# A change to a kernel

A Trainium2 kernel in raw Bass. Each change is traced through the code before it is run; then its result is given, and at the end why.

## The inputs

From the reference program:

~~~python
D_MODEL = 1024
BATCH = 1
SEQ = 256
DEPTH = 1
RET_HEADS = 8
RET_DK = 64
RET_DV = 128
DN_HEADS = 8
DN_DK = 128
DN_DV = 128
CHUNK = 128
SHORT_CONV = 4
FFN_CONV = 3
D_FF = 2816
ROPE_BASE = 10000.0
EPS = 1e-6
GN_EPS = 1e-5
RET_QK = RET_HEADS * RET_DK
RET_V = RET_HEADS * RET_DV
DN_QK = DN_HEADS * DN_DK
DN_V = DN_HEADS * DN_DV
SPLITS = (RET_QK, RET_QK, RET_V, RET_V, DN_QK, DN_QK, DN_V, DN_V, DN_HEADS, DN_HEADS, D_MODEL, D_MODEL)
D_IN = sum(SPLITS)
DN_CONV_CH = 2 * DN_QK + DN_V
DEPTH_2 = 2
N_META = 16
N_MIXERS = 2
EXPAND = 2
D_INNER = EXPAND * D_MODEL
RMS_EPS = 1e-6
N_RWKV_LAYERS = (DEPTH_2 + 1) // 2
N_MLA_LAYERS = DEPTH_2 // 2
RWKV_HEAD = 64
RWKV_HEADS = D_INNER // RWKV_HEAD
DECAY_LORA = 64
AAA_LORA = 64
RWKV_WIDTHS = (D_INNER, D_INNER, D_INNER, D_INNER, DECAY_LORA, AAA_LORA)
N_LERP = len(RWKV_WIDTHS)
RWKV_IN = sum(RWKV_WIDTHS)
GN_EPS_2 = 64e-5
MLA_HEADS = 16
QK_NOPE = 128
QK_ROPE = 64
V_HEAD = 128
Q_LORA = 512
KV_LORA = 256
Q_BLOCK = 128
def setup_inputs(seed=0):
    out = dict(first_inputs(seed))
    for name, value in second_inputs(seed + 1).items():
        if name != "x":
            out[name + "_2"] = value
    return out
def setup_inputs(seed=0):
    import zlib
    import numpy as np
    out = dict(_drawn_inputs(seed))
    spreads = {}
    factors = {'ffn_conv_b': 3.617,
     'rwkv_k_k_2': 3.21,
     'rwkv_ln_w_2': 2.977,
     'mla_q_norm_2': 5.043,
     'mla_kv_norm_2': 3.786,
     'rwkv_ln_b_2': 3.705}
    for name, (base, spread) in spreads.items():
        noise = np.random.default_rng([zlib.crc32(name.encode()), seed]).standard_normal(out[name].shape)
        drawn = base * np.exp(spread * noise) if base else spread * noise
        out[name] = __import__('jax').numpy.asarray(drawn.astype(out[name].dtype))
    for name, factor in factors.items():
        out[name] = (out[name] * factor).astype(out[name].dtype)
    return out
~~~

## The kernel

This version passes the check below. Parts that the changes do not touch are left out, as marked.

~~~python
from contextlib import ExitStack
import numpy as np
import concourse.bass as bass
from concourse import mybir
F32 = mybir.dt.float32
F32R = mybir.dt.float32r
ALU = mybir.AluOpType
ACT = mybir.ActivationFunctionType
AX_X = mybir.AxisListType.X
P = 128
D = 1024
DT = D // P
T1 = 256
# ... lines 14 to 16 left out
CH = 128
# ... lines 18 to 21 left out
PAIRS = RH // 2
RCH = [(0, META), (META, CH), (META + CH, CH)]
INNER = 2048
IT = INNER // P
AH = 16
LEVELS = 7
EPS = 1e-6
GN_EPS = 1e-5
# ... lines 30 to 43 stand in the diff
RW_G, RW_WLO = 3 * INNER, 4 * INNER
MLA_CKV, MLA_ROPE, MLA_G = 512, 768, 832
def weight_order():
    def tile(w, k, m, off=0):
# ... lines 48 to 89 left out
FILL = {"start": 1, "bonus": 1, "grams": 4, "gram0": 4, "first": 4}
for _l in range(1, LEVELS):
    FILL.update({f"y{_l}": 2, f"delta{_l}": 2 if _l <= 4 else 1})
# ... lines 93 to 98 left out
    names = list(FILL)
    n = RW_AHEAD + sum(RW_OUTS) * p + sum(FILL[x] for x in names[:names.index(slot) + 1])
    return min(n, sum(RW_OUTS) * PAIRS)
# ... lines 102 to 107 stand in the diff
    DN_FILL.update({f"y{_l}": 0 if _l == 4 else 2, f"delta{_l}": 1 if _l == 6 else 2})
DN_FILL.update({"wv": 1, "s": 1, "v1": 1})
assert sum(DN_FILL.values()) == DN_BLOCKS, sum(DN_FILL.values())
def dn_fill_end(g, slot):
    names = list(DN_FILL)
    return DN_BLOCKS * g + sum(DN_FILL[x] for x in names[:names.index(slot) + 1])
RET_FILL = {}
# ... lines 115 to 124 stand in the diff
    return sum(RET_FILL[x] for x in names[:names.index(slot) + 1])
NBLOCKS = len(weight_order())
NCHUNKS = -(-NBLOCKS // CB)
VECTORS = [("g_mix", 8), ("ret_norm_g", 8), ("dn_conv_w", 96), ("dn_norm_g", 1), ("g_ffn", 8),
# ... lines 129 to 131 left out
           ("mla_kv_norm_2", 2), ("a_log", 1), ("dt_bias", 1)]
VOFF, _at = {}, 0
for _name, _n in VECTORS:
    VOFF[_name] = _at
    _at += _n
# ... lines 137 to 199 left out
def build(nc, xT, metaT, wstream, vecs, consts, decays, wdbda, wlora, outT):
    ctx = ExitStack()
    with ctx:
# ... lines 203 to 205 left out
        def S(name):
            if name not in sems:
                sems[name] = ctx.enter_context(nc.semaphore(name))
            return sems[name]
# ... lines 210 to 216 left out
        sd = sb("sd", [P, T2])
# ... lines 218 to 220 left out
        def part(name, shape, dtype=F32R):
# ... lines 222 to 242 left out
        def area(at, *dims):
            n = int(np.prod(dims))
            assert at + n <= ARENA, (at, n)
            v = arena[:, at:at + n]
            if len(dims) == 2:
                v = v.rearrange("p (a b) -> p a b", a=dims[0])
            elif len(dims) == 3:
                v = v.rearrange("p (a b c) -> p a b c", a=dims[0], b=dims[1])
            elif len(dims) == 4:
                v = v.rearrange("p (a b c d) -> p a b c d", a=dims[0], b=dims[1], c=dims[2])
            taken[0] = at + n
            return v
        raw = area(0, 24, T1 + 3)
        dz, gr, gd = area(0, 8, T1), area(2048, 8, T1), area(4096, 8, T1)
        conv = area(6216, 24, T1)
        qkraw = area(taken[0], 8, T1)
        ro = qkraw
# ... lines 260 to 262 left out
        rgate = area(taken[0], 8, T1)
        assert taken[0] == AT_SCORES
        sT = area(taken[0], 2, 384)
        rn2 = area(taken[0], 512)
        sq2 = area(taken[0], 512)
        wdb = area(taken[0] + 8 * T1, 8, 16)
# ... lines 269 to 275 stand in the diff
        ATd = area(taken[0], 4, P)
        attn = area(taken[0], 4, P)
        Td = area(taken[0], 2, P)
# ... lines 279 to 283 left out
        rn2b = area(26712, 512)
# ... lines 285 to 359 left out
        bank = [ctx.enter_context(nc.psum_tensor(f"bank{i}", [P, 512], F32)) for i in range(8)]
        def C(name, n=P, rows_=P):
            return con[0:rows_, COFF[name]:COFF[name] + n]
        def V(name, t, rows_=P):
            return vec[0:rows_, VOFF[name] + t:VOFF[name] + t + 1]
        def eps_col(i):
            return con[:, COFF["eps"] + i:COFF["eps"] + i + 1]
# ... lines 367 to 390 left out
        first_units = len(unit_start)
# ... lines 392 to 415 left out
        def split_lo(engine, ops, i, signal):
            whole, hi, lo, c = unit(i)
            engine.wait_ge(loaded[c % SLOTS], 16 * (c // SLOTS + 1))
            engine.wait_ge(S("w_hi_ready"), i + 1)
            ops.tensor_tensor(lo, whole, hi.bitcast(F32), ALU.subtract).then_inc(S(signal), 1)
        @block.sync
        def _(sp):
            sp.dma_start(h[:, :, META:], xT).then_inc(S("x_loaded"), 16)
            first = COFF["mean128"]
            sp.dma_start(con[:, 0:first], consts[:, 0:first]).then_inc(S("con_first"), 16)
            sp.dma_start(vec[:, :], vecs).then_inc(S("vec_loaded"), 16)
            for c in range(NCHUNKS):
                before = (c - SLOTS) * CB
                if before in unit_at:
                    sp.wait_ge(S("w_lo_even"), unit_at[before] // 2 + 1)
                    sp.wait_ge(S("w_lo_odd"), unit_at[before] // 2 + 1)
                elif c >= SLOTS:
# ... lines 433 to 440 stand in the diff
            for half in range(2):
                sp.wait_ge(S("h_tile"), 32 + 4 * (half + 1))
                sp.dma_start(outT[:, 4 * half:4 * half + 4, :], h[:, 4 * half:4 * half + 4, META:]).then_inc(S("out_stored"), 16)
            sp.wait_ge(S("out_stored"), 32)
        @block.tensor
        def _(pe):
# ... lines 447 to 449 left out
            def weights(width=1):
                b = blk[0]
                c = b // CB
                if c > seen[0]:
                    seen[0] = c
                    pe.wait_ge(loaded[c % SLOTS], 16 * (c // SLOTS + 1))
# ... lines 456 to 458 left out
            def free_bank():
                if pn[0] >= 2:
                    pe.wait_ge(S("proj_taken"), pn[0] - 1)
# ... lines 462 to 464 left out
            def project(rhs, kt, T, signal=None, base=0):
# ... lines 466 to 470 left out
                ins.then_inc(S("proj_done"), 1)
            def project_split(x_hi, x_lo, kt, signal=None, base=0, T=T1):
# ... lines 473 to 487 left out
                ins.then_inc(S("proj_done"), 1)
            def project_tokens(lhs, kt, spans):
                b0 = blk[0]
                for t, (a, n) in enumerate(spans):
# ... lines 492 to 495 left out
                    ins.then_inc(S("proj_done"), 1)
# ... lines 497 to 531 left out
            ins.then_inc(S("dbda_done"), 1)
# ... lines 533 to 545 left out
            def ret_fill(slot):
                while ret_filled[0] < ret_fill_end(slot):
# ... lines 548 to 551 left out
                    if k == DT - 1:
                        ins.then_inc(S("proj_done"), 1)
                    ret_filled[0] += 1
            ret_scores(0)
            for hd in range(H1):
# ... lines 557 to 562 left out
                o = bank[5 + hd % 2]
                nc.tensor.matmul(o[:, 0:256], vtok[:, 0, hd * P:(hd + 1) * P], sT[:, hd % 2, 0:256], start=True, stop=False)
                nc.tensor.matmul(o[:, 128:256], vtok[:, 1, hd * P:(hd + 1) * P], sT[:, hd % 2, 256:384], start=False, stop=True)\
                    .then_inc(S("ret_out"), 1)
# ... lines 567 to 579 stand in the diff
                ins = nc.tensor.matmul(bank[3][:, 8 * j:8 * j + 8], rows[0:8, r, c * CH:(c + 1) * CH], C("ident", 8, 8),
                                       start=True, stop=True)
            ins.then_inc(S("cols_done"), 1)
            ret_fill("cols")
            pe.wait_ge(S("cols_taken"), 1)
            for n in range(8):
                pe.wait_ge(S("l2_sq"), n + 1)
                nc.tensor.matmul(bank[3][:, :], C("ones"), sq2, start=True, stop=True).then_inc(S("l2_sum"), 1)
# ... lines 588 to 590 left out
            def dn_fill(upto):
                while dn_filled[0] < upto:
# ... lines 593 to 599 left out
                    if k == DT - 1:
                        ins.then_inc(S("proj_done"), 1)
# ... lines 602 to 614 left out
            def dn_grams(g):
                for m, hd, t in dn_tiles(g):
                    nc.tensor.matmul(bank[5][:, m * P:(m + 1) * P], conv[:, hd, t], conv[:, 8 + hd, t], start=True, stop=True)
                for m, hd, t in dn_tiles(g):
                    nc.tensor.transpose(bank[6][:, m * P:(m + 1) * P], conv[:, 16 + hd, t], C("ident"))
                for m, hd, t in dn_tiles(g):
                    ins = nc.tensor.transpose(bank[7][:, m * P:(m + 1) * P], conv[:, hd, t], C("ident"))
                ins.then_inc(S("dn_grams"), 1)
            pe.wait_ge(S("l2_done"), 8)
            pe.wait_ge(S("cols_taken"), 1)
            dn_begin(0)
# ... lines 626 to 632 stand in the diff
                dn_fill(dn_fill_end(g, "first"))
                for l in range(1, LEVELS):
                    pe.wait_ge(S("dn_step"), 7 * g + l)
# ... lines 636 to 638 left out
                    for i in range(2):
                        ins = nc.tensor.transpose(bank[3][:, i * P:(i + 1) * P], U[:, 0, 2 * i:2 * i + 2, :].rearrange("p a b -> p (a b)"),
                                                  C("ident"))
# ... lines 642 to 689 left out
                nc.tensor.matmul(bank[6][:, :], C("mean128"), sq2, start=True, stop=True).then_inc(S("dn_var"), 1)
# ... lines 691 to 712 left out
            ins.then_inc(S("proj_done"), 1)
            filled = [0]
            current = [None]
            def fill(upto):
                while filled[0] < upto:
# ... lines 718 to 740 left out
                    if k == RW_OUTS[j] - 1:
                        ins.then_inc(S("proj_done"), 1)
# ... lines 743 to 745 left out
            def fill_out(n):
                for t, k, ends in out_blocks[outs_filled[0]:outs_filled[0] + n]:
                    if t < 2 and k == 0:
                        pe.wait_ge(S("proj_taken"), pn[0] - 1 + t)
# ... lines 750 to 752 left out
                    if ends:
                        ins.then_inc(S("proj_done"), 1)
# ... lines 755 to 819 left out
            def center(p):
                pe.wait_ge(S("rw_ys"), p + 1)
                nc.tensor.matmul(bank[5][:, 0:T2], C("center64"), ys, start=True, stop=True).then_inc(S("rw_centered"), 1)
            def variance(p):
                pe.wait_ge(S("rw_sq"), p + 1)
                nc.tensor.matmul(bank[6][:, 0:T2], C("mean64"), sqr, start=True, stop=True).then_inc(S("rw_var"), 1)
            pe.wait_ge(S("proj_taken"), pn[0])
# ... lines 827 to 911 left out
            pe.wait_ge(S("proj_taken"), pn[0] + 1)
# ... lines 913 to 929 left out
            nc.tensor.matmul(bank[3][:, 0:T2], C("perm"), kr[:, 0, :], start=True, stop=True).then_inc(S("kr_swapped"), 1)
# ... lines 931 to 936 left out
            def project_q(hd):
                if hd % 2 == 0:
                    project_split(cqn_hi, cqn_lo, 4, T=T2)
                    raw = pn[0]
                project_split(cqn_hi, cqn_lo, 4, T=T2)
                if hd % 2 == 0:
                    pe.wait_ge(S("proj_taken"), raw)
# ... lines 944 to 948 left out
            def scores(hd):
# ... lines 950 to 952 left out
                pe.wait_ge(S("proj_taken"), in_ready[hd])
# ... lines 954 to 1003 left out
        def _(act):
            taken_n = [0]
            parts_done = [0]
            chain = [0]
            def link(ins):
                chain[0] += 1
                ins.then_inc(S("act_chain"), 1)
                act.wait_ge(S("act_chain"), chain[0])
            def take(out, func=ACT.Copy, rows_=slice(0, P), n=T1, **kw):
                i = taken_n[0]
                taken_n[0] += 1
                act.wait_ge(S("proj_done"), i + 1 + parts_done[0])
                nc.scalar.activation(out, bank[i % 2][rows_, 0:n], func, **kw).then_inc(S("proj_taken"), 1)
            norm_n = [0]
            def norm_square(src, slot, T):
                nc.scalar.activation(sq[:, slot, 0:T], src, ACT.Square).then_inc(S("norm_sq"), 1)
# ... lines 1020 to 1031 left out
            def split_hi(upto):
                while split[0] < min(upto, len(unit_start)):
                    i = split[0]
                    split[0] += 1
                    whole, hi, _, c = unit(i)
                    act.wait_ge(loaded[c % SLOTS], 16 * (c // SLOTS + 1))
                    if i >= HALVES:
                        act.wait_ge(*unit_used(i - HALVES))
                    nc.scalar.activation(hi, whole, ACT.Copy).then_inc(S("w_hi_ready"), 1)
# ... lines 1041 to 1050 left out
            def take_and_square(out, slot, b=None):
# ... lines 1052 to 1055 left out
                act.wait_ge(S("proj_done"), i + 1 + parts_done[0])
                norm_square(b[:, 0:T2], slot, T2)
                nc.scalar.activation(out, b[:, 0:T2], ACT.Copy).then_inc(S("proj_taken"), 1)
# ... lines 1059 to 1062 left out
            split_hi(1)
            for t in range(DT):
                act.wait_ge(S("u_tile"), t + 1)
                nc.scalar.activation(in_hi[:, t, :], u[:, t, 0:T1], ACT.Copy).then_inc(S("u_hi_ready"), 1)
            split_hi(HALVES)
            act.wait_ge(S("vec_loaded"), 16)
            act.wait_ge(S("con_loaded"), 16)
# ... lines 1070 to 1098 stand in the diff
                    b = ret_took[0]
                    take((dz, gr)[b // 8][:, b % 8, :])
                    ret_took[0] += 1
            for hd in range(H1):
# ... lines 1103 to 1123 stand in the diff
                    ret_take("cols")
# ... lines 1125 to 1132 stand in the diff
                        .then_inc(S("l2_sq"), 1)
                else:
                    act.wait_ge(S("proj_taken"), taken_n[0])
                    nc.scalar.activation(dz, dz, ACT.Silu).then_inc(S("dz_ready"), 1)
                ret_take(f"l{n}")
            dn_took = [0]
            def dn_take(upto):
                while (dn_took[0] + 1) * DT <= upto:
                    b = dn_took[0]
                    take((gd, u)[b // 8][:, b % 8, 0:T1])
                    dn_took[0] += 1
            def dn_root(g):
                act.wait_ge(S("dn_var"), g + 1)
                nc.scalar.activation(rn2, bank[6][:, :], ACT.Sqrt, bias=eps_col(0)).then_inc(S("dn_sd"), 1)
            def dn_tokens(g):
                act.wait_ge(S("dn_grams"), g + 1)
                for i in range(2):
                    hd = 2 * g + i
                    for c in range(2):
                        m = 2 * i + c
                        nc.scalar.activation(vb[:, m, :], bank[6][:, m * P:(m + 1) * P], ACT.Copy, scale=cols[:, 8 * c + hd:8 * c + hd + 1])
                    nc.scalar.activation(kdec[:, i, :], bank[7][:, 2 * i * P:(2 * i + 1) * P], ACT.Copy, scale=cols[:, 32 + hd:33 + hd])
                    ins = nc.scalar.activation(kbg[:, i, :], bank[7][:, (2 * i + 1) * P:(2 * i + 2) * P], ACT.Copy,
                                               scale=cols[:, 40 + hd:41 + hd])
# ... lines 1157 to 1160 left out
            act.wait_ge(S("cols_taken"), 1)
            for g in range(4):
                act.wait_ge(S("dn_diff"), g + 1)
# ... lines 1164 to 1170 stand in the diff
                act.wait_ge(S("dn_turned"), g + 1)
                link(nc.scalar.activation(A2d, bank[2][:, :].rearrange("p (a b) -> p a b", a=4), ACT.Copy))
                dn_pack(g, 1)
                dn_take(dn_fill_end(g, "first"))
# ... lines 1175 to 1198 left out
                nc.scalar.activation(sq2, bank[5][:, :], ACT.Square).then_inc(S("dn_o_sq"), 1)
            dn_root(3)
            nc.scalar.activation(gr, gr, ACT.Sigmoid)
            nc.scalar.activation(gd, gd, ACT.Sigmoid).then_inc(S("gates_ready"), 1)
# ... lines 1203 to 1210 left out
            def up_silu(m):
                act.wait_ge(S("upc_ready"), m + 1)
                nc.scalar.activation(prod[:, m, :], upc[:, 2 * (m % 2), :], ACT.Silu).then_inc(S("up_silu"), 1)
# ... lines 1214 to 1227 left out
            act.wait_ge(S("proj_done"), taken_n[0] + 1 + parts_done[0])
# ... lines 1229 to 1232 left out
            nc.scalar.activation(lo[64:128, 1, :], bank[i % 2][64:128, 0:T2], ACT.Copy).then_inc(S("proj_taken"), 1)
            took = [0]
            def take_rwkv(q, j):
# ... lines 1236 to 1240 left out
                if j == R_K:
                    take(gin[:, q % 2, 2, :], n=T2)
                    act.wait_ge(S("proj_taken"), taken_n[0])
                    nc.scalar.activation(kk2, gin[:, q % 2, 2, :], ACT.Square, scale=V("rwkv_k_k_2", q)).then_inc(S("rw_kk2"), 1)
# ... lines 1245 to 1257 left out
                else:
                    i = taken_n[0]
                    taken_n[0] += 1
                    act.wait_ge(S("proj_done"), i + 1 + parts_done[0])
# ... lines 1262 to 1264 left out
                    nc.scalar.activation(gtanh, bank[i % 2][:, 0:T2], ACT.Tanh, scale=0.5).then_inc(S("proj_taken"), 1)
# ... lines 1266 to 1269 left out
            def exponentials(q):
# ... lines 1271 to 1274 left out
                nc.scalar.activation(Wp, dd, ACT.Exp, scale=-DECAY_C).then_inc(S("rw_w"), 1)
# ... lines 1276 to 1290 left out
            def square(p):
# ... lines 1292 to 1294 left out
                nc.scalar.activation(sqr, bank[5][:, 0:T2], ACT.Square).then_inc(S("rw_sq"), 1)
            def deviation(p):
# ... lines 1297 to 1299 left out
                nc.scalar.activation(sdn, bank[6][:, 0:T2], ACT.Sqrt, bias=eps_col(2)).then_inc(S("rw_sd"), 1)
# ... lines 1301 to 1413 left out
            def take_k_gate(hd):
# ... lines 1415 to 1421 left out
                act.wait_ge(S("proj_done"), i + 1 + parts_done[0])
# ... lines 1423 to 1425 left out
                nc.scalar.activation(atanh, bank[i % 2][:, 0:T2], ACT.Tanh, scale=0.5).then_inc(S("proj_taken"), 1)
# ... lines 1427 to 1451 left out
        def _(dve):
            chain = [0]
            V_ = nc.vector
            def link(ins):
                chain[0] += 1
                ins.then_inc(S("dve_chain"), 1)
                dve.wait_ge(S("dve_chain"), chain[0])
# ... lines 1459 to 1469 left out
            V_.memset(raw[:, :, 0:3], 0.0).then_inc(S("raw_zeroed"), 1)
# ... lines 1471 to 1474 left out
            def split_even(upto):
                while 2 * evens[0] < min(upto, len(unit_start)):
                    split_lo(dve, V_, 2 * evens[0], "w_lo_even")
                    evens[0] += 1
            split_even(1)
            for t in range(DT):
                dve.wait_ge(S("u_tile"), t + 1)
                dve.wait_ge(S("u_hi_ready"), t + 1)
                V_.tensor_tensor(in_lo[:, t, :], u[:, t, 0:T1], in_hi[:, t, :].bitcast(F32), ALU.subtract).then_inc(S("u_lo_ready"), 1)
            dve.wait_ge(S("con_loaded"), 16)
            split_even(8 + 2)
            dve.wait_ge(S("swapped"), 1)
            cosb, sinb = C("cos", T1), C("sin", T1)
            link(V_.tensor_tensor(qk, qkraw, over(cosb, 8), ALU.mult))
            for g in range(4):
                ins = V_.tensor_tensor(qkraw[:, 2 * g:2 * g + 2, :], bank[3 + g][:, :].rearrange("p (a b) -> p a b", a=2),
# ... lines 1491 to 1548 stand in the diff
                    n = 4 * s + g
                    dve.wait_ge(S("l2_sd"), n + 1)
                    rn = (rn2, rn2b)[n % 2]
                    link(V_.reciprocal(rn, rn))
                    cc = conv[:, 8 * s + 2 * g:8 * s + 2 * g + 2, :]
                    V_.scalar_tensor_tensor(out=cc, in0=cc, scalar=sc, in1=rn.rearrange("p (a b) -> p a b", a=2),
                                            op0=ALU.mult, op1=ALU.mult).then_inc(S("l2_done"), 1)
            dve.wait_ge(S("cols_taken"), 1)
            idd = over(C("ident"), 4)
            def dn_inverse(g, quarter):
# ... lines 1559 to 1561 left out
                V_.reciprocal(rn2[:, t], rn2[:, t]).then_inc(S("dn_inv"), 1)
            def dn_scale(g, i):
                dve.wait_ge(S("dn_inv"), 4 * g + 4)
                V_.scalar_tensor_tensor(out=conv[:, 16 + 2 * g + i, :], in0=bank[5][:, i * T1:(i + 1) * T1], scalar=V("dn_norm_g", 0),
                                        in1=rn2[:, i * T1:(i + 1) * T1], op0=ALU.mult, op1=ALU.mult).then_inc(S("dn_out"), 1)
            def dn_gate(g):
# ... lines 1568 to 1570 left out
                z = conv[:, 16 + 2 * g:18 + 2 * g, :]
                V_.tensor_tensor(z, z, dz[:, 2 * g:2 * g + 2, :], ALU.mult).then_inc(S("dn_gated"), 1)
            for g in range(4):
                dve.wait_ge(S("dn_bcast"), g + 1)
                if g >= 1:
                    dve.wait_ge(S("dn_e_ready"), g)
                for i in range(2):
                    hd = 2 * g + i
                    for c in range(2):
# ... lines 1580 to 1586 stand in the diff
                V_.tensor_tensor(ATd, bank[4][:, :].rearrange("p (a b) -> p a b", a=4), Ea, ALU.mult).then_inc(S("dn_A"), 1)
                dve.wait_ge(S("dn_A"), g + 1)
                link(V_.tensor_tensor(Ea, ATd, over(C("pair"), 4), ALU.mult))
                V_.tensor_tensor(first_halves(Upd[1]), by_bit1(Ea), by_bit1(over(C("ident"), 4)), ALU.add).then_inc(S("dn_step"), 1)
                for l in range(1, LEVELS):
# ... lines 1592 to 1596 left out
                    elif g >= 1 and l == 3:
                        dn_scale(g - 1, 0)
                    elif g >= 1 and l == 4:
                        dn_gate(g - 1)
                    elif l == 5:
# ... lines 1602 to 1608 stand in the diff
                    if l == LEVELS - 1:
                        ins = V_.tensor_tensor(Ud[:, :, 64:], odd, delta, ALU.subtract)
                    else:
                        ins = V_.tensor_tensor(after(Upd[(l + 1) % 2], l, 1), halves(odd, l), halves(delta, l), ALU.subtract)
# ... lines 1613 to 1615 left out
                    elif g >= 1 and l == 3:
                        dn_scale(g - 1, 1)
                    elif l == 4:
                        link(V_.tensor_tensor(Em, Em, over(C("causal"), 4), ALU.mult))
# ... lines 1620 to 1626 left out
            dve.wait_ge(S("proj_taken"), 68 + 16)
            link(V_.tensor_tensor(gd, gd, sq[:, :, 0:T1], ALU.mult))
            V_.tensor_tensor(gr, gr, gd, ALU.add).then_inc(S("merged"), 1)
            def add_to_h(outs, first, base):
                for b in range(DT):
                    if base:
                        split_even(down_units(b))
                    dve.wait_ge(S("proj_taken"), first + b + 1)
                    V_.tensor_tensor(h[:, b, META:], h[:, b, META:], outs[:, b, :], ALU.add).then_inc(S("h_tile"), 1)
# ... lines 1636 to 1640 left out
            for t in range(DT):
                dve.wait_ge(S("u_tile"), DT + t + 1)
                dve.wait_ge(S("u_hi_ready"), DT + t + 1)
                V_.tensor_tensor(u_lo[:, t, :], u[:, t, 0:T1], u_hi[:, t, :].bitcast(F32), ALU.subtract).then_inc(S("u_lo_ready"), 1)
            V_.memset(up[:, :, 0:2], 0.0).then_inc(S("up_zeroed"), 1)
            for m in range(FT + 1):
                if m < FT:
                    s = 2 * (m % 2)
                    split_even(first_units + 2 * m + 3)
                    dve.wait_ge(S("proj_taken"), 92 + 2 * m + 2)
# ... lines 1651 to 1653 left out
                    for tap in (2, 0, 1):
                        for j in range(2):
                            w = V("ffn_conv_w", tap * 44 + j * FT + m)
                            src, dst = up[:, s + j, tap:tap + T1], upc[:, s + j, :]
# ... lines 1658 to 1677 left out
            V_.tensor_tensor(dx[:, :, 1:], u[:, :, 0:T2 - 1], u[:, :, 1:], ALU.subtract).then_inc(S("dx_ready"), 1)
# ... lines 1679 to 1707 left out
            def feats_sums(q):
                sg = gin[:, q % 2, 0, :]
                dve.wait_ge(S("proj_taken"), p0 + 8 * q + R_A + 1)
# ... lines 1711 to 1716 left out
            def feats_decay(q):
                sg = gin[:, q % 2, 0, :]
                V_.tensor_tensor(fcol[:, q % 3], cs[:, META - 1:META + CH:CH], mids, ALU.add)
                V_.tensor_tensor(dd, cs, sg, ALU.subtract).then_inc(S("rw_cs"), 1)
            def feats_gain(q):
                link(V_.tensor_scalar(kp, gin[:, q % 2, 1, :], 1.0, V("rwkv_k_a_2", q), ALU.subtract, ALU.mult))
            def feats_key(q):
                dve.wait_ge(S("proj_taken"), p0 + 8 * q + R_K + 1)
# ... lines 1725 to 1730 left out
            def feats_bonus(q):
                dve.wait_ge(S("proj_taken"), p0 + 8 * q + R_R + 1)
                V_.scalar_tensor_tensor(out=tk, in0=gin[:, q % 2, 3, :], scalar=V("rwkv_r_k_2", q), in1=kp, op0=ALU.mult, op1=ALU.mult)
            def feats_norm(q, half):
                t = slice(half * T2 // 2, (half + 1) * T2 // 2)
                if half == 0:
                    dve.wait_ge(S("proj_taken"), p0 + 8 * q + R_KK + 1)
# ... lines 1738 to 1755 left out
            for p in range(PAIRS):
# ... lines 1757 to 1780 left out
                dve.wait_ge(S("proj_taken"), p0 + 8 * p + R_BONUS + 1)
                V_.tensor_tensor(bonv[:, p % 3, :], bonv[:, p % 3, :], gin[:, p % 2, 4, :], ALU.mult).then_inc(S("rw_bonus_taken"), 1)
                for l in range(1, LEVELS):
# ... lines 1784 to 1788 left out
                    ahead = p + 1 < PAIRS
                    if l == 1:
                        dve.wait_ge(S("proj_taken"), p0 + 8 * p + R_G + 1)
                        V_.scalar_tensor_tensor(out=gate[:, p % 3, :], in0=gtanh, scalar=1.0, in1=gate[:, p % 3, :],
                                                op0=ALU.add, op1=ALU.mult).then_inc(S("rw_gated"), 1)
# ... lines 1794 to 1837 left out
            def post(layer):
# ... lines 1839 to 1842 left out
                for t in range(DT):
                    if t == 0:
                        dve.wait_ge(S("proj_taken"), (n1, n_all)[layer])
                    link(V_.scalar_tensor_tensor(out=mixed[:, t, :], in0=mixed[:, t, :], scalar=V("norm_post_2", 8 * layer + t),
                                                 in1=rs[:, :], op0=ALU.mult, op1=ALU.mult))
                    V_.tensor_tensor(h[:, t, :], h[:, t, :], mixed[:, t, :], ALU.add).then_inc(S("h_tile"), 1)
# ... lines 1849 to 1860 left out
            V_.tensor_tensor(kr[:, 1, :], kr[:, 1, :], kr[:, 0, :], ALU.add).then_inc(S("kr_ready"), 1)
# ... lines 1862 to 1865 left out
            for full, hi, lo_, tiles in ((ckvn, ckvn_hi, ckvn_lo, 2), (u, u2_hi, u2_lo, DT), (cqn, cqn_hi, cqn_lo, 4)):
                if full is cqn:
                    dve.wait_ge(S("cq_ready"), 4)
                for t in range(tiles):
                    n += 1
                    dve.wait_ge(S("mla_hi"), n)
                    V_.tensor_tensor(lo_[:, t, :], full[:, t, :], hi[:, t, :].bitcast(F32), ALU.subtract).then_inc(S("mla_lo"), 1)
            split_even(ffn_end + HALVES)
            def rotate_q(hd):
# ... lines 1875 to 1878 left out
                V_.tensor_tensor(q[:, 2, :], q[:, 1, :], q[:, 0, :], ALU.add).then_inc(S("qr_ready"), 1)
            def gated(hd):
                g = hin[:, hd % 2, 2, :]
                dve.wait_ge(S("proj_taken"), gate_taken[hd])
                V_.scalar_tensor_tensor(out=g, in0=atanh, scalar=1.0, in1=g, op0=ALU.add, op1=ALU.mult).then_inc(S("at_gated"), 1)
# ... lines 1884 to 1892 left out
            for hd in range(AH):
# ... lines 1894 to 1899 left out
                V_.tensor_tensor(pr2[0:META, pb, :], bank[4][0:META, 0:T2], C("amask2", T2, META), ALU.add).then_inc(S("at_masked"), 1)
# ... lines 1901 to 1920 left out
        def _(pool):
# ... lines 1922 to 1939 left out
            for row, dst in ((2, xs[:, 2]), (3, xs[:, 3])):
# ... lines 1941 to 1944 left out
                nc.gpsimd.tensor_tensor(dst, dst, u[:, :, :], ALU.add).then_inc(S("lerped_pool"), 1)
# ... lines 1946 to 1962 left out
    for hd in range(AH):
# ... lines 1964 to 2003 left out
~~~

## The check

Each version is built for the chip and then run in the instruction-level simulator with its race detector on. The run must end, and the outputs must be finite and agree with the reference within bounds. A version can fail by a data race, a semaphore race, a deadlock, NaN or inf, wrong values, a read of memory that it has not written, or a refusal by the build. The simulator fills memory that was never written with NaN and refuses most reads of bytes that still belong to an earlier tile.

## Change 1, to the kernel above

~~~diff
--- before.py
+++ after.py
@@ -30,14 +30,14 @@
 GN_EPS_2 = 64e-5
 DECAY_C = float(np.exp(-0.5))
 SCALE_A = float(192 ** -0.5)
-ARENA = 33908
+ARENA = 31860
 AT_QK, AT_SCORES, AT_COLS = 14408, 20552, 26104
 MLA_END = 16240
 FFN_END = 2064 + (FT + DT) * T1
 CB = 16
 UB = 8
 HALVES = 3
-SLOTS = 5
+SLOTS = 6
 SPLITS = (512, 512, 1024, 1024, 1024, 1024, 1024, 1024, 8, 8, 1024, 1024)
 OFF = [int(v) for v in np.cumsum((0,) + SPLITS)]
 O_RQ, O_RK, O_RV, O_RG, O_DQ, O_DK, O_DV, O_DZ, O_DB, O_DA, O_GR, O_GD = OFF[:12]
@@ -102,6 +102,7 @@
 def outs_at(n):
     q, r = divmod(n, sum(RW_OUTS))
     return 8 * q + sum(1 for i in range(8) if sum(RW_OUTS[:i + 1]) <= r)
+CONV_FROM = (8, 0, 16)
 DN_BLOCKS = (8 + 8) * DT // 4
 DN_FILL = {"start": 5, "first": 3}
 for _l in range(1, LEVELS):
@@ -115,10 +116,10 @@
 for _h in range(8):
     RET_FILL.update({f"s{_h}": 2, f"o{_h}": 2})
 for _g in range(4):
-    RET_FILL.update({f"c{_g}": 2, f"v{_g}": 3})
+    RET_FILL.update({f"c{_g}": 3, f"v{_g}": 3})
 RET_FILL["cols"] = 4
 for _n in range(8):
-    RET_FILL[f"l{_n}"] = 9
+    RET_FILL[f"l{_n}"] = 8 + _n % 2
 assert sum(RET_FILL.values()) == 16 * DT, sum(RET_FILL.values())
 def ret_fill_end(slot):
     names = list(RET_FILL)
@@ -269,7 +270,9 @@
         rows = area(taken[0], 6, T1)
         cols = area(taken[0], 48)
         assert taken[0] == AT_COLS
-        decay = area(31860, 8, T1)
+        decay_parts = [area(AT_SCORES + HALVES * UB * P, 3, T1), area(AT_COLS + DT * T1 + HALVES * UB * P, 2, T1),
+                       area(AT_SCORES + 768 + 1024, 3, T1)]
+        decay = [part_[:, i, :] for part_ in decay_parts for i in range(part_.shape[1])]
         base = 6216 + 6144 + 2048
         Em = area(base, 4, P)
         Ea = area(taken[0], 4, P)
@@ -433,8 +436,14 @@
                     sp.wait_ge(S("proj_done"), last_reader[c - SLOTS])
                 sp.dma_start(ring[:, (c % SLOTS) * CB * P:(c % SLOTS + 1) * CB * P], wstream[c])\
                   .then_inc(loaded[c % SLOTS], 16)
-                if c == SLOTS:
-                    sp.dma_start(decay, decays.rearrange("p (a b) -> p a b", a=8)).then_inc(S("decay_loaded"), 16)
+                if c in (16, 384 // CB + SLOTS):
+                    by_head = decays.rearrange("p (a b) -> p a b", a=8)
+                    if c == 16:
+                        sp.dma_start(decay_parts[0], by_head[:, 0:3, :]).then_inc(S("decay_loaded"), 16)
+                        sp.dma_start(decay_parts[1], by_head[:, 3:5, :]).then_inc(S("decay_loaded"), 16)
+                    else:
+                        sp.wait_ge(S("proj_done"), 44)
+                        sp.dma_start(decay_parts[2], by_head[:, 5:8, :]).then_inc(S("decay_loaded"), 16)
                 if c == 1:
                     sp.dma_start(con[:, first:], consts[:, first:]).then_inc(S("con_loaded"), 16)
                     sp.dma_start(wdb, wdbda.rearrange("p (a b) -> p a b", a=8)).then_inc(S("wdb_loaded"), 16)
@@ -567,13 +576,15 @@
                 ret_fill(f"o{hd}")
             for g in range(4):
                 pe.wait_ge(S("ret_out_taken"), 2 * g + 2)
-                if g >= 1:
-                    pe.wait_ge(S("ret_normed"), g)
-                nc.tensor.matmul(bank[7][:, :], C("center128"), ro[:, 2 * g:2 * g + 2, :], start=True, stop=True)\
+                if g >= 2:
+                    pe.wait_ge(S("ret_normed"), g - 1)
+                nc.tensor.matmul(bank[5 + 2 * (g % 2)][:, :], C("center128"), ro[:, 2 * g:2 * g + 2, :], start=True, stop=True)\
                     .then_inc(S("ret_centered"), 1)
                 ret_fill(f"c{g}")
                 pe.wait_ge(S("ret_sq"), g + 1)
-                nc.tensor.matmul(bank[2][:, :], C("mean128"), sq2, start=True, stop=True).then_inc(S("ret_var"), 1)
+                if g >= 2:
+                    pe.wait_ge(S("ret_sd"), g - 1)
+                nc.tensor.matmul(bank[2 + 4 * (g % 2)][:, :], C("mean128"), sq2, start=True, stop=True).then_inc(S("ret_var"), 1)
                 ret_fill(f"v{g}")
             pe.wait_ge(S("rows_ready"), 1)
             for j, (r, c) in enumerate(((0, 0), (0, 1), (2, 0), (2, 1), (3, 0), (4, 1))):
@@ -626,7 +637,7 @@
             for g in range(4):
                 dn_fill(dn_fill_end(g, "start"))
                 pe.wait_ge(S("dn_A"), g + 1)
-                pe.wait_ge(S("dn_eg"), g + 1)
+                pe.wait_ge(S("dn_exp"), 2 * g + 2)
                 for m in range(4):
                     ins = nc.tensor.transpose(bank[2][:, m * P:(m + 1) * P], ATd[:, m, :], C("ident"))
                 ins.then_inc(S("dn_turned"), 1)
@@ -1070,29 +1081,41 @@
             for b in range(8):
                 split_hi(b + HALVES)
                 take(qkraw[:, b, :])
-            split_hi(8 + HALVES)
             for g in range(2):
                 for t in range(2):
                     take(vtok[:, t, g * 512:(g + 1) * 512], n=512)
+                if g == 0:
+                    split_hi(8 + HALVES)
+            def take_conv(b):
+                i = taken_n[0]
+                taken_n[0] += 1
+                act.wait_ge(S("proj_done"), i + 1)
+                nc.scalar.activation(raw[:, b, 3:], bank[i % 2][:, 0:T1], ACT.Copy)
+                w = V("dn_conv_w", 72 + CONV_FROM[b // 8] + b % 8)
+                nc.scalar.activation(conv[:, b, :], bank[i % 2][:, 0:T1], ACT.Copy, scale=w).then_inc(S("proj_taken"), 1)
+            def conv_silu(s):
+                act.wait_ge(S("conv_done"), s + 1)
+                nc.scalar.activation(conv[:, 8 * s:8 * s + 8, :], conv[:, 8 * s:8 * s + 8, :], ACT.Silu)\
+                    .then_inc(S("conv_silu"), 1)
             act.wait_ge(S("raw_zeroed"), 1)
             for b in range(24):
                 split_hi(8 + b + HALVES)
-                take(raw[:, b, 3:])
+                take_conv(b)
             for b in range(8):
                 split_hi(min(32 + b + HALVES, first_units))
-                take(rgate[:, b, :], ACT.Silu)
-            act.wait_ge(S("dbda_done"), 1)
-            nc.scalar.activation(rows[0:8, 0, :], bank[2][0:8, 0:T1], ACT.Sigmoid)
-            nc.scalar.activation(rows[0:8, 1, :], bank[2][0:8, T1:2 * T1], ACT.Identity, bias=V("dt_bias", 0, 8))\
-                .then_inc(S("row_y"), 1)
-            act.wait_ge(S("row_abs"), 1)
-            link(nc.scalar.activation(rows[0:8, 5, :], rows[0:8, 5, :], ACT.Exp))
-            nc.scalar.activation(rows[0:8, 5, :], rows[0:8, 5, :], ACT.Ln, bias=1.0)
-            nc.scalar.activation(sd[0:8, 0:1], V("a_log", 0, 8), ACT.Exp).then_inc(S("row_ln"), 1)
-            for s in range(3):
-                act.wait_ge(S("conv_done"), s + 1)
-                nc.scalar.activation(conv[:, 8 * s:8 * s + 8, :], conv[:, 8 * s:8 * s + 8, :], ACT.Silu)\
-                    .then_inc(S("conv_silu"), 1)
+                take(rgate[:, b, :])
+                if b == 0:
+                    act.wait_ge(S("dbda_done"), 1)
+                    nc.scalar.activation(rows[0:8, 0, :], bank[2][0:8, 0:T1], ACT.Sigmoid)
+                    nc.scalar.activation(rows[0:8, 1, :], bank[2][0:8, T1:2 * T1], ACT.Identity, bias=V("dt_bias", 0, 8))\
+                        .then_inc(S("row_y"), 1)
+                elif b == 3:
+                    act.wait_ge(S("row_abs"), 1)
+                    link(nc.scalar.activation(rows[0:8, 5, :], rows[0:8, 5, :], ACT.Exp))
+                    nc.scalar.activation(rows[0:8, 5, :], rows[0:8, 5, :], ACT.Ln, bias=1.0)
+                    nc.scalar.activation(sd[0:8, 0:1], V("a_log", 0, 8), ACT.Exp).then_inc(S("row_ln"), 1)
+                elif b in (5, 6):
+                    conv_silu(b - 5)
             ret_took = [0]
             def ret_take(slot):
                 while (ret_took[0] + 1) * DT <= ret_fill_end(slot):
@@ -1103,21 +1126,26 @@
                 act.wait_ge(S("ret_out"), hd + 1)
                 nc.scalar.activation(ro[:, hd, :], bank[5 + hd % 2][:, 0:T1], ACT.Copy).then_inc(S("ret_out_taken"), 1)
                 ret_take(f"o{hd}")
+                if hd == 2:
+                    act.wait_ge(S("proj_taken"), 44)
+                    nc.scalar.activation(rgate, rgate, ACT.Silu).then_inc(S("conv_silu"), 1)
+                elif hd == 4:
+                    conv_silu(2)
             act.wait_ge(S("rows_g"), 1)
             nc.scalar.activation(rows[0:8, 3, 0:CH], rows[0:8, 3, 0:CH], ACT.Exp)
             nc.scalar.activation(rows[0:8, 4, :], rows[0:8, 2, :], ACT.Exp).then_inc(S("rows_exp"), 1)
             for g in range(4):
                 act.wait_ge(S("ret_centered"), g + 1)
-                nc.scalar.activation(sq2, bank[7][:, :], ACT.Square).then_inc(S("ret_sq"), 1)
+                nc.scalar.activation(sq2, bank[5 + 2 * (g % 2)][:, :], ACT.Square).then_inc(S("ret_sq"), 1)
                 ret_take(f"c{g}")
                 act.wait_ge(S("ret_var"), g + 1)
-                if g >= 1:
-                    act.wait_ge(S("ret_normed"), g)
-                nc.scalar.activation(rn2, bank[2][:, :], ACT.Sqrt, bias=eps_col(1)).then_inc(S("ret_sd"), 1)
+                if g >= 2:
+                    act.wait_ge(S("ret_normed"), g - 1)
+                nc.scalar.activation((rn2, rn2b)[g % 2], bank[2 + 4 * (g % 2)][:, :], ACT.Sqrt, bias=eps_col(1)).then_inc(S("ret_sd"), 1)
                 ret_take(f"v{g}")
             act.wait_ge(S("cols_done"), 1)
             nc.scalar.activation(cols, bank[3][:, 0:48], ACT.Copy).then_inc(S("cols_taken"), 1)
-            act.wait_ge(S("conv_silu"), 3)
+            act.wait_ge(S("conv_silu"), 4)
             for n in range(8):
                 if n == 0:
                     nc.scalar.activation(sq2, conv[:, 0:2, :].rearrange("p a b -> p (a b)"), ACT.Square).then_inc(S("l2_sq"), 1)
@@ -1125,8 +1153,8 @@
                 act.wait_ge(S("l2_sum"), n + 1)
                 if n >= 2:
                     act.wait_ge(S("l2_done"), n - 1)
-                if n == 0:
-                    act.wait_ge(S("ret_normed"), 4)
+                if n < 2:
+                    act.wait_ge(S("ret_normed"), 3 + n)
                 nc.scalar.activation((rn2, rn2b)[n % 2], bank[3][:, :], ACT.Sqrt, bias=eps_col(0)).then_inc(S("l2_sd"), 1)
                 if n < 7:
                     nc.scalar.activation(sq2, conv[:, 2 * n + 2:2 * n + 4, :].rearrange("p a b -> p (a b)"), ACT.Square)\
@@ -1164,7 +1192,7 @@
                 nc.scalar.activation(Em, Em, ACT.Exp).then_inc(S("dn_exp"), 1)
                 for i in range(2):
                     ins = nc.scalar.activation(eg[:, i, :], bank[2][:, i * T1 + P:(i + 1) * T1], ACT.Exp)
-                ins.then_inc(S("dn_eg"), 1)
+                ins.then_inc(S("dn_exp"), 1)
                 if g >= 1:
                     dn_root(g - 1)
                 dn_take(dn_fill_end(g, "start"))
@@ -1491,58 +1519,61 @@
                                        over(sinb, 2), ALU.mult)
             link(ins)
             V_.tensor_tensor(qk, qk, qkraw, ALU.add).then_inc(S("qk_ready"), 1)
-            for s, first in enumerate((8, 0, 16)):
+            def rows_abs():
+                dve.wait_ge(S("row_y"), 1)
+                link(V_.tensor_scalar(rows[0:8, 5, :], rows[0:8, 1, :], -1.0, None, ALU.mult))
+                link(V_.tensor_tensor(rows[0:8, 5, :], rows[0:8, 5, :], rows[0:8, 1, :], ALU.min))
+                V_.tensor_scalar(rows[0:8, 1, :], rows[0:8, 1, :], 0.0, None, ALU.max).then_inc(S("row_abs"), 1)
+            def rows_decay():
+                dve.wait_ge(S("row_ln"), 1)
+                dve.wait_ge(S("row_abs"), 1)
+                link(V_.tensor_tensor(rows[0:8, 1, :], rows[0:8, 1, :], rows[0:8, 5, :], ALU.add))
+                link(V_.tensor_scalar(rows[0:8, 1, :], rows[0:8, 1, :], sd[0:8, 0:1], -1.0, ALU.mult, ALU.mult))
+                link(V_.memset(rows[0:8, 5, :], 1.0))
+                for c in range(2):
+                    t = slice(c * CH, (c + 1) * CH)
+                    ins = V_.tensor_tensor_scan(rows[0:8, 2, t], rows[0:8, 5, t], rows[0:8, 1, t], 0.0, ALU.mult, ALU.add)
+                link(ins)
+                V_.tensor_scalar(rows[0:8, 3, 0:CH], rows[0:8, 2, 0:CH], rows[0:8, 2, CH - 1:CH], -1.0, ALU.subtract, ALU.mult)\
+                    .then_inc(S("rows_g"), 1)
+            for s, first in enumerate(CONV_FROM):
                 ahead = 8 + 8 * (s + 1) + 2
                 split_even(ahead)
                 dve.wait_ge(S("proj_taken"), 12 + 8 * (s + 1))
-                for n, tap in enumerate((3, 0, 1, 2)):
-                    split_even(min(ahead + 2 * n + 2, first_units))
+                for n, tap in enumerate((0, 1, 2)):
+                    split_even(min(ahead + 2 * n + 4, first_units))
                     for b in range(8):
                         w = V("dn_conv_w", tap * 24 + first + b)
                         src, dst = raw[:, 8 * s + b, tap:tap + T1], conv[:, 8 * s + b, :]
-                        if tap == 3:
-                            ins = V_.tensor_scalar(dst, src, w, None, ALU.mult)
-                        else:
-                            ins = V_.scalar_tensor_tensor(out=dst, in0=src, scalar=w, in1=dst, op0=ALU.mult, op1=ALU.add)
+                        ins = V_.scalar_tensor_tensor(out=dst, in0=src, scalar=w, in1=dst, op0=ALU.mult, op1=ALU.add)
                     if tap != 2:
                         link(ins)
+                    if s == 2 and tap == 1:
+                        rows_abs()
                 ins.then_inc(S("conv_done"), 1)
-            dve.wait_ge(S("row_y"), 1)
-            link(V_.tensor_scalar(rows[0:8, 5, :], rows[0:8, 1, :], -1.0, None, ALU.mult))
-            link(V_.tensor_tensor(rows[0:8, 5, :], rows[0:8, 5, :], rows[0:8, 1, :], ALU.min))
-            V_.tensor_scalar(rows[0:8, 1, :], rows[0:8, 1, :], 0.0, None, ALU.max).then_inc(S("row_abs"), 1)
-            dve.wait_ge(S("row_ln"), 1)
-            dve.wait_ge(S("row_abs"), 1)
-            link(V_.tensor_tensor(rows[0:8, 1, :], rows[0:8, 1, :], rows[0:8, 5, :], ALU.add))
-            link(V_.tensor_scalar(rows[0:8, 1, :], rows[0:8, 1, :], sd[0:8, 0:1], -1.0, ALU.mult, ALU.mult))
-            link(V_.memset(rows[0:8, 5, :], 1.0))
-            for c in range(2):
-                t = slice(c * CH, (c + 1) * CH)
-                ins = V_.tensor_tensor_scan(rows[0:8, 2, t], rows[0:8, 5, t], rows[0:8, 1, t], 0.0, ALU.mult, ALU.add)
-            link(ins)
-            V_.tensor_scalar(rows[0:8, 3, 0:CH], rows[0:8, 2, 0:CH], rows[0:8, 2, CH - 1:CH], -1.0, ALU.subtract, ALU.mult)\
-                .then_inc(S("rows_g"), 1)
-            dve.wait_ge(S("decay_loaded"), 16)
+            rows_decay()
             for hd in range(H1):
+                dve.wait_ge(S("decay_loaded"), 32 if hd < 5 else 48)
                 dve.wait_ge(S("ret_scores"), hd + 1)
                 if hd >= 2:
                     dve.wait_ge(S("ret_out"), hd - 1)
-                V_.tensor_tensor(sT[:, hd % 2, 0:256], bank[3 + hd % 2][:, 0:256], decay[:, hd, :], ALU.mult)
-                V_.tensor_tensor(sT[:, hd % 2, 256:384], bank[3 + hd % 2][:, 256:384], decay[:, hd, 0:128], ALU.mult)\
+                V_.tensor_tensor(sT[:, hd % 2, 0:256], bank[3 + hd % 2][:, 0:256], decay[hd], ALU.mult)
+                V_.tensor_tensor(sT[:, hd % 2, 256:384], bank[3 + hd % 2][:, 256:384], decay[hd][:, 0:128], ALU.mult)\
                     .then_inc(S("ret_decayed"), 1)
             dve.wait_ge(S("rows_exp"), 1)
             V_.scalar_tensor_tensor(out=rows[0:8, 4, :], in0=rows[0:8, 4, :], scalar=-1.0, in1=rows[0:8, 0, :],
                                     op0=ALU.mult, op1=ALU.mult).then_inc(S("rows_ready"), 1)
             for g in range(4):
                 dve.wait_ge(S("ret_sd"), g + 1)
-                link(V_.reciprocal(rn2, rn2))
+                rn = (rn2, rn2b)[g % 2]
+                link(V_.reciprocal(rn, rn))
                 for i in range(2):
                     hd = 2 * g + i
-                    ins = V_.scalar_tensor_tensor(out=ro[:, hd, :], in0=bank[7][:, i * T1:(i + 1) * T1], scalar=V("ret_norm_g", hd),
-                                                  in1=rn2[:, i * T1:(i + 1) * T1], op0=ALU.mult, op1=ALU.mult)
+                    ins = V_.scalar_tensor_tensor(out=ro[:, hd, :], in0=bank[5 + 2 * (g % 2)][:, i * T1:(i + 1) * T1],
+                                                  scalar=V("ret_norm_g", hd), in1=rn[:, i * T1:(i + 1) * T1], op0=ALU.mult, op1=ALU.mult)
                 ins.then_inc(S("ret_normed"), 1)
             dve.wait_ge(S("ret_normed"), 4)
-            dve.wait_ge(S("proj_taken"), 44)
+            dve.wait_ge(S("conv_silu"), 3)
             V_.tensor_tensor(ro, ro, rgate, ALU.mult).then_inc(S("ret_gated"), 1)
             for s, sc in ((0, 1.0), (1, float(DN_SCALE))):
                 for g in range(4):
@@ -1580,7 +1611,7 @@
                         ins = V_.tensor_scalar(Em[:, 2 * i + c, :], bank[2][:, i * T1 + c * P:i * T1 + (c + 1) * P],
                                                cols[:, 16 + 8 * c + hd:17 + 8 * c + hd], 0.0, ALU.subtract, ALU.min)
                 ins.then_inc(S("dn_diff"), 1)
-                dve.wait_ge(S("dn_exp"), g + 1)
+                dve.wait_ge(S("dn_exp"), 2 * g + 1)
                 link(V_.tensor_tensor(Ea, Em, over(C("strict"), 4), ALU.mult))
                 link(V_.tensor_tensor(Ea, Ea, bank[3][:, :].rearrange("p (a b) -> p a b", a=4), ALU.mult))
                 dve.wait_ge(S("dn_keys"), g + 1)
@@ -1602,7 +1633,7 @@
                         dve.wait_ge(S("dn_grams"), g + 1)
                         V_.tensor_tensor(attn, bank[5][:, :].rearrange("p (a b) -> p a b", a=4), Em, ALU.mult)
                     elif l == 6:
-                        dve.wait_ge(S("dn_eg"), g + 1)
+                        dve.wait_ge(S("dn_exp"), 2 * g + 2)
                         V_.tensor_tensor(qd, conv[:, 8 + 2 * g:10 + 2 * g, CH:], eg, ALU.mult).then_inc(S("dn_e_ready"), 1)
                     dve.wait_ge(S("dn_delta"), 6 * g + l)
                     odd, delta = Upd[l % 2][:, 1], bank[4][:, 0:2 * P].rearrange("p (g n) -> p g n", g=4)
~~~

### Trace

1. The hunks, in the diff's order.
   - ARENA drops from 33908 to 31860 and SLOTS goes from 5 to 6.
   - CONV_FROM is new. RET_FILL counts change for `c{g}` and `l{n}`.
   - `decay` becomes three arena pieces and a list of eight head views.
   - The sync queue loads decay by three DMAs on `decay_loaded`, at c = 16 and c = 30.
   - PE: `ret_centered` alternates banks 5 and 7, `ret_var` alternates 2 and 6, and the waits on `ret_normed` are relaxed. `dn_eg` is folded into `dn_exp`.
   - ACT: `take_conv` writes raw and a scaled conv, the Silus are batched, `rows` work is interleaved, `conv_silu` now counts to 4, and `rn2`/`rn2b` alternate.
   - DVE: tap 3 is gone, the `rows` work is split up, decay waits are 32 or 48, and `rn` alternates.

2. Sizes. ARENA shrinks by 2048 fp32 columns, 8192 bytes. One more slot adds CB*P = 2048 columns of the same width if `ring` is F32R. The net is zero, so space raises nothing on the printed lines.

3. RET_FILL sum: 16 slots of 2 make 32; c is 4*3 = 12; v is 4*3 = 12; cols is 4; the l slots are 8,9,8,9,8,9,8,9 = 68. The total is 128 = 16*8, so the assertion holds.

4. Decay pieces. Piece 0 is 20552+3072 = 23624 to 24392, ending exactly at `wdb` (22344+2048 = 24392). Piece 1 is 26104+2048+3072 = 31224 to 31736, below 31860. Piece 2 is 20552+1792 = 22344 to 23112, just past `sq2`. Pieces 0 and 1 sit above regions of 3072 columns that match the weight halves. The allocations that would show another tenant are left out. Piece 2 lies over 20552..23624, and its DMA waits for `proj_done` 44, when the 44 split projections have finished reading. That closes it for the halves.

5. Can `decay_loaded` >= 32 be met by the third DMA's partial increments? The Trainium skill's DMA page warns that two DMAs in flight sharing a semaphore can satisfy a wait early. The third DMA follows the load of chunk 30, whose slot was chunk 24, blocks 384 to 399. The first 384 blocks are the 44 projections (64+64+192+64). So chunk 24 is read by fill blocks 0 and 1, and the wait is for `proj_done` 46. That takes 16 fill matmuls; s0,o0,...,s3,o3 supply exactly 16. PE passes head 3 only after `ret_decayed`, and DVE gives that only after its wait for 32 at head 0. The third DMA therefore starts after the first two have landed, and the question closes. Head 5 needs 48, and the DMA depends only on head 3, so there is no cycle.

6. `conv_silu`: the increments are conv_silu(0) and (1) at b = 5 and 6, rgate at hd = 2, and conv_silu(2) at hd = 4. All are on ACT, a strict FIFO. DVE's wait for 3 covers rgate, and ACT's wait for 4 covers all of them. `conv_done` 3 comes from DVE before its decay loop, and DVE needs `row_ln`, which ACT issues at b = 3, only after that. `rows_abs` needs `row_y`, issued at b = 0. No cycle appears.

7. `take_conv`: the raw write and the conv write are both ACT; the second carries `proj_taken`. DVE waits for 12+8(s+1): 20, 28, 36. The weight column is 72 + CONV_FROM + b%8, which is tap*24 with tap 3. The removed tap-3 multiply is thus replaced. ACT has waited for `vec_loaded` 16 before this.

8. `dn_exp`: ACT increments twice per g, Em then eg. DVE waits for 2g+1 before reading Em and 2g+2 before reading eg, and PE waits for 2g+2. At g = 0 these are 1, 2 and 2; at g = 3 they are 7, 8 and 8. One in-order engine supplies them all.

9. Alternated norm buffers. `rn2` at g = 2 waits for `ret_normed` 1, and `rn2b` at g = 3 waits for 2. In the L2 loop n = 0 waits for 3 (g = 2 used rn2), and n = 1 for 4. Bank 2 at g = 2 waits for `ret_sd` 1, and bank 6 at g = 3 for `ret_sd` 2. These close.

10. Bank 5 in the first normalization trip. Writers and readers before it in the head loop: `o = bank[5 + hd % 2]` gives bank 5 to heads 0, 2, 4 and 6. ACT reads it by `nc.scalar.activation(ro[:, hd, :], bank[5 + hd % 2]...)` and signals `ret_out_taken`. Head 6's read raises that count to 7. PE at g = 0 executes `pe.wait_ge(S("ret_out_taken"), 2 * g + 2)`, a wait for 2, then writes all of bank 5 (`5 + 2 * 0`). Formerly this write went to bank 7, which no head uses. What orders the write after head 6's read?

11. Candidates for closing it. The per-head waits stand in lines left out; bank reuse requires at head 7 only that head 5's read of bank 6 is done, a count of 6. `ret_decayed` 8 is raised by DVE after `ret_out` 6, a PE count, and says nothing of ACT's seventh read. Through o7 the fill is 32 matmuls, four blocks. The fourth block starts at matmul 24, in slot s6; a two-bank rule there needs only the second block taken, which ACT does at o3. The fifth block starts in `ret_fill("c0")`, after the write. The sync engine's waits up to here follow PE progress or the weight splits. `ret_sq` 1 would imply all eight takes, but it comes after this matmul.

12. Following it: with `ret_out` 7 raised, ACT may lag before its copy of head 6, while PE does head 7, its fills and the center matmul into bank 5. ACT's read of bank 5 for head 6 and PE's write have no edge. The PSUM page of the Trainium skill says two engines on one bank and quadrant at once are a collision; here the same bytes are also overwritten. For comparison, bank 7 at g = 1 has no earlier head, and bank 6 at g = 1 follows `ret_sq` 2, after all takes.

13. Weighing. Space, counts, the decay semaphore and the Silu counts close. The unordered pair on bank 5 at g = 0 remains, with the left-out per-head lines as the sole place for a stronger wait. The forecast is a data race between PE's first `center128` matmul and ACT's copy of head 6 out of bank 5.

Verdict before the run: it fails with a data race (chance of passing: 14 in 100).

### Result

The version deadlocked.

~~~text
DeadlockException: Deadlock detected!
simulate(): machine quiescent with 20 timeline(s) still parked — deadlock:
  core 0 I-12727: parked on SemWait { wait: SyncWait { sync_type: semaphore, id: 219, ant_name: Some("w_hi_ready"), wait_mode: sem_ge_imm, wait_value: Some(39), wait_reg: None }, receive_overhead_ns: 7 }
  core 0 I-131: parked on SemWait { wait: SyncWait { sync_type: semaphore, id: 111, ant_name: Some("w_lo_even"), wait_mode: sem_ge_imm, wait_value: Some(20), wait_reg: None }, receive_overhead_ns: 0 }
  core 0 I-1511: parked on SemWait { wait: SyncWait { sync_type: semaphore, id: 120, ant_name: Some("proj_taken"), wait_mode: sem_ge_imm, wait_value: Some(41), wait_reg: None }, receive_overhead_ns: 12 }
  core 0 I-15864: parked on SemWait { wait: SyncWait { sync_type: semaphore, id: 219, ant_name: Some("w_hi_ready"), wait_mode: sem_ge_imm, wait_value: Some(40), wait_reg: None }, receive_overhead_ns: 35 }
[cut]
~~~

## Trying a fix

The message, cut after four timelines, parks waits on `w_hi_ready` 39 and 40, `w_lo_even` 20 and `proj_taken` 41. In DVE's trip s = 2, `ahead` is 34, and the changed `+ 4` makes `split_even` reach 40 at tap 1. Unit 38 waits for `w_hi_ready` 39. ACT has split 38 units at b = 3 and waits there for `row_abs`; it splits unit 38 only at b = 4. DVE raises `row_abs` in `rows_abs()`, after that split. Its 40 takes leave PE short of 41. Pool likely holds the wait for 40, sync that for 20. The split at tap 1 must stop at 38; `+ 2` gives 36, 38, 40 and keeps the interleaving. Separately, steps 10 to 12 show bank 5 unordered at g = 0; a count of 7 covers head 6.

~~~diff
--- before.py
+++ after.py
@@ -576,5 +576,5 @@
                 ret_fill(f"o{hd}")
             for g in range(4):
-                pe.wait_ge(S("ret_out_taken"), 2 * g + 2)
+                pe.wait_ge(S("ret_out_taken"), max(7, 2 * g + 2))
                 if g >= 2:
                     pe.wait_ge(S("ret_normed"), g - 1)
@@ -1542,5 +1542,5 @@
                 dve.wait_ge(S("proj_taken"), 12 + 8 * (s + 1))
                 for n, tap in enumerate((0, 1, 2)):
-                    split_even(min(ahead + 2 * n + 4, first_units))
+                    split_even(min(ahead + 2 * n + 2, first_units))
                     for b in range(8):
                         w = V("dn_conv_w", tap * 24 + first + b)
~~~

At tap 1 DVE now needs only `w_hi_ready` 37, which ACT raises at b = 2, so `row_abs` follows and ACT goes on to b = 4. Tap 2 still reaches 40. The wait for 7 adds no cycle, because ACT's seventh copy depends only on work PE issued earlier. What remains is a fault the deadlock hid: the decay pieces, the earlier writes to `conv`, or the sixth slot may meet a tenant in left-out lines. A pass is more likely than not. Chance of passing: 76 in 100.

The patched version passed the check.

The run confirms that the patched version passes; it was not run on a chip. The `+ 2` cures the cycle. No run tested the bank 5 wait alone; its need rests on left-out per-head waits. It gives up the g = 0 center matmul's overlap with later head reads; centering g = 0 in bank 7 would avoid that. "depends only on work PE issued earlier" is false: ACT also waits for DVE's `conv_done` 3 at hd = 4, already raised.

## Why change 1 failed

The rule comes from the code: two in-order streams deadlock when each waits for a signal queued behind the other's wait. Before the change, ACT ran the row work after all eight gates, so it withheld no half from DVE while waiting for `row_abs`, and `rows_abs`'s work stood after DVE's last conv tap. A chip would hang too.

The trace in hindsight. Step 6 is false where it says "No cycle appears." It checked only the named inputs of `rows_abs`, not the instructions queued before it on DVE. Step 1 never listed the change of the `split_even` bound from `+ 2` to `+ 4`, and no step visited it, though both sides of the comparison are in the diff. With tap 3 gone, that edit leaves each remaining tap's bound as it was: in trip s = 2, tap 1 reached 40 before the change too. What is new is that `row_abs` is raised after that split but before tap 2, while ACT waits for it at b = 3. Step 4 is also loose where it calls the 44 projections split: by the `split_hi` bounds the four takes of `vtok` use no split units. That does not touch the deadlock.

Steps 10 to 12 named another possible fault, on bank 5. The first run stopped in the gate projections, before that point, and the patched version adds a wait there, so no run shows whether it was real; the printed lines show no order for it. Step 13 ranked it first, though the deadlock is met earlier and on every schedule.

To carry over. When a signal or the wait for it is moved within an engine's stream, compare the running counts of every wait queued before the signal with what the waiting engine has issued by then. Look-ahead bounds such as those of `split_even` and `split_hi` belong in that comparison.
